# Transformer layer with two attention branches and product-key expert feed-forward

A Trainium2 kernel in Tile, and a series of changes to it. Each change is traced through the code, then its result is given.

The kernel runs one layer over nine 128-row tiles, taken in the two groups of `GROUPS`; tile 8 holds the sampled rows, which also attend to cached keys and values. For each of eight units it projects keys, queries and values, runs `prompt` or `decode` attention, and passes the keys and values of tiles 0 to 2 to the second group through `kT_d` and `v_d`. Routing then picks 128 experts per row. Tiles 8, 0, 1 and 2 fetch their experts' rows one at a time with indirect DMAs in `gather_steps`, while tiles 3 to 7 run all 16384 experts as dense matmuls, with weights from `G_d`. Pools hand out slots by tag, and the framework derives the semaphore waits between conflicting accesses to tiles from the recorded reads and writes.

## The inputs

The reference program's inputs, by name, type and shape:

~~~text
x_prompt: float32 [1, 1024, 1024]
x_sample: float32 [8, 16, 1024]
cache_a_k: float32 [1, 8, 2048, 8, 64]
cache_a_v: float32 [1, 8, 2048, 8, 64]
cache_a_logf: float32 [1, 8, 2048, 8]
cache_b_k: float32 [1, 8, 512, 8, 64]
cache_b_v: float32 [1, 8, 512, 8, 64]
p_prompt: float32 [1, 1, 1024, 256]
p_sample: float32 [1, 8, 16, 256]
g_mix: float32 [1, 1024]
w_in: float32 [1, 1024, 5128]
b_f: float32 [1, 8]
qn_a: float32 [1, 64]
kn_a: float32 [1, 64]
qn_b: float32 [1, 64]
kn_b: float32 [1, 64]
rel_bias_b: float32 [1, 8, 257]
w_up_a: float32 [1, 512, 1024]
w_up_b: float32 [1, 512, 1024]
w_out: float32 [1, 1024, 1024]
g_ffn: float32 [1, 1024]
peer_wq: float32 [1, 1024, 1024]
peer_subkeys: float32 [1, 8, 2, 128, 64]
peer_u: float32 [1, 16384, 1024]
peer_v: float32 [1, 16384, 1024]
g_ple: float32 [1, 1024]
w_ple_gate: float32 [1, 1024, 1024]
w_ple_proj: float32 [1, 256, 1024]
~~~

## The kernel

This version passes the check below. Parts that the changes do not touch are left out, as marked.

~~~python
import math
from contextlib import ExitStack
import concourse.bass as bass
import concourse.tile as tile
from concourse import mybir
from concourse.masks import make_identity
F32 = mybir.dt.float32
F32R = mybir.dt.float32r
BF = mybir.dt.bfloat16
I32 = mybir.dt.int32
U32 = mybir.dt.uint32
AF = mybir.ActivationFunctionType
OP = mybir.AluOpType
AX = mybir.AxisListType
PSUM = bass.MemoryType.PSUM
P = 128
D = 1024
NT = 9
TS = 8
BIG = 1.0e30
EPS = 1e-6
GROUPS = ([8, 0, 1, 2], [3, 4, 5, 6, 7])
DENSE = (3, 4, 5, 6, 7)
PRE = tuple(range(3, 128, 4)) + tuple(range(1, 128, 32))
KC = 15
NP = 4
SM = 6
PB = (2, 2)
SETUP = -1500
SC = 3
NH = (6, 5)
RING = 4
GD = 2
SR = 2
UNITS = (4, 0, 1, 5, 2, 6, 3, 7)
LOW = -1000000
# ... lines 37 to 39 left out
FILL = -300000
MID = (-500000, 0)
def build(tc, I, O, dbg=None, stop=None):
    nc = tc.nc
    top = ExitStack()
    def pool(stack, name, bufs=1, **kw):
        return stack.enter_context(tc.tile_pool(name=name, bufs=bufs, reuse_waits="tile", **kw))
# ... lines 47 to 50 left out
    def psum(stack, nb, ns, w):
        nonlocal psb, psz, pss
        psb = pool(stack, f"psb{w}", nb, space=PSUM)
        psz = pool(stack, f"psz{w}", 2, space=PSUM)
        pss = pool(stack, f"pss{w}", ns, space=PSUM)
        wide[0] = w
    def sbank(name):
        return pss.tile([P, wide[0]], F32, tag="s2", name=name)
    small = pool(top, "small", SM)
    gat = steps = None
    def bank(name, w=512):
        return psb.tile([P, 512], F32, tag="b1", name=name)
    def zbank(name):
        return psz.tile([P, 512], F32, tag="z", name=name)
    def evac(out, in_):
        nc.scalar.copy(out, in_)
    ident = const.tile([P, P], F32, name="ident")
    make_identity(nc, ident)
    ident_b = const.tile([P, P], BF, name="ident_b")
    nc.vector.tensor_copy(ident_b, ident)
    half = const.tile([P, 8], F32, name="half")
    nc.vector.memset(half, -0.5)
    m_diag = const.tile([P, P], BF, name="m_diag")
    m_corner = const.tile([P, 64], BF, name="m_corner")
    nc.vector.memset(m_corner[0:64, :], 0.0)
    nc.vector.memset(m_corner[64:128, :], BIG)
    m_new = [const.tile([P, P], BF, name=f"m_new{s}") for s in range(2)]
    m_blk = [const.tile([P, P], BF, name=f"m_blk{s}") for s in range(2)]
    sel_p = const.tile([P, 8, P], F32R, name="sel_p")
    qn = const.tile([P, 2], F32, name="qn")
    kn = const.tile([P, 2, P], F32, name="kn")
    bfv = const.tile([P, 8], F32, name="bfv")
    rb0 = const.tile([P, 8], F32, name="rb0")
    def const_loads():
        nc.sync.dma_start(qn, I["qn"])
        nc.vector.tensor_scalar(qn, qn, -0.125, None, op0=OP.mult)
        nc.sync.dma_start(kn, I["kn"].rearrange("(o a) c -> o a c", o=1).broadcast_to([P, 2, P]))
        nc.sync.dma_start(bfv, I["b_f"].rearrange("(o a) -> o a", o=1).broadcast_to([P, 8]))
        nc.sync.dma_start(rb0, I["rb0"].rearrange("(o a) -> o a", o=1).broadcast_to([P, 8]))
    lf_d = dram.tile([8, P], F32, name="lf_d")
    kT_d = dram.tile([8, P, 1024], F32, name="kT_d")
    v_d = dram.tile([8, P, 8, P], F32, name="v_d")
# ... lines 93 to 96 left out
    def wpools(stack, name, w, ns, nh):
        nonlocal wst, whl
        wmax[0] = w
        wst = pool(stack, f"wst{name}", ns)
        whl = pool(stack, f"whl{name}", nh)
    carry = act.tile([40, 1], F32, name="carry")
    cP = act.tile([P, 1024], F32R, name="cP")
    ones = act.tile([P, 1], F32, name="ones")
    nc.vector.memset(ones, 1.0)
    def setup_masks(dec):
        sel_s = dec.tile([P, 8, P], F32R, name="sel_s", bufs=1)
        def tmp(name):
            return dec.tile([P, 512], F32, tag="kc", name=name, bufs=KC)
# ... lines 110 to 113 left out
        def keep(out, in_, pattern, fill, base, cm):
            nc.gpsimd.affine_select(out, in_, pattern=pattern, compare_op=OP.is_ge, fill=fill,
                                    base=base, channel_multiplier=cm)
# ... lines 117 to 155 left out
    def wload(src, nk, w, name, extra=None, eng=None):
        out = []
        tot = w + (8 if extra is not None else 0)
        for k0 in range(0, nk, 2):
            n = min(2, nk - k0)
            st = wst.tile([P, 2, wmax[0]], F32, tag="st", name=f"{name}s{k0}")
# ... lines 162 to 164 left out
            hi = whl.tile([P, 2, wmax[0]], F32R, tag="hi", name=f"{name}h{k0}")
            lo = whl.tile([P, 2, wmax[0]], F32R, tag="lo", name=f"{name}l{k0}")
# ... lines 167 to 171 left out
    def mm3(out, lh, ll, ws, a=0, b=None, first=True, last=True):
        nk = len(ws)
        for k, (wh, wl) in enumerate(ws):
            nc.tensor.matmul(out, lh[:, k, :], wh[:, a:b], start=first and k == 0, stop=False)
            nc.tensor.matmul(out, lh[:, k, :], wl[:, a:b], start=False, stop=False)
            nc.tensor.matmul(out, ll[:, k, :], wh[:, a:b], start=False, stop=last and k == nk - 1)
    def rstd_of(ss, n, w, name):
        r = small.tile([P, 8], F32, tag="rstd", name=f"{name}r")
        nc.vector.tensor_scalar(r[:, 0:w], ss, 1.0 / n, EPS, op0=OP.mult, op1=OP.add)
        nc.gpsimd.tensor_tensor(r[:, 0:w], r[:, 0:w], half[:, 0:w], op=OP.pow)
        return r[:, 0:w]
# ... lines 183 to 197 left out
    def norm_phase(g, tiles, aT):
# ... lines 199 to 201 left out
        for t in tiles:
            xs.append(row.tile([P, D], F32, tag="x", name=f"x{t}", bufs=len(tiles) if g == 0 else 2))
            nc.sync.dma_start(xs[-1], I["x"][t * P:(t + 1) * P, :])
            if len(xs) == 1:
                gm = row.tile([P, D], F32, name=f"gm{g}", bufs=1)
# ... lines 207 to 209 left out
        for n, t in enumerate(tiles):
            x = xs[n]
            sq = row.tile([P, D], F32, tag="sq", name=f"sq{t}")
            ss = small.tile([P, 8], F32, tag="ss", name=f"ss{t}")
            nc.scalar.activation(sq, x, AF.Square, accum_out=ss[:, 0:1])
            r = rstd_of(ss[:, 0:1], D, 1, f"n1{t}")
            nc.vector.scalar_tensor_tensor(sq, x, r, gm, op0=OP.mult, op1=OP.mult)
            transposed(aT, sq, n * P, f"n1{t}")
        rs.close()
    def attention_phase(g, tiles, aT, yT):
        st = ExitStack()
        nts = len(tiles)
        aTh, aTl = aT
        npr = max([t + 1 for t in tiles if t != TS] + [0])
        slot = {t: t for t in range(npr)}
        slot[TS] = npr
        WK = npr * P
        pmax[0] = WK
        wpools(st, f"u{g}", 392, 2, NH[g])
        at = pool(st, f"at{g}", 2)
        dec = pool(st, f"dec{g}", 2) if TS in tiles else None
        if dec is not None:
            with tc.high_priority(offset=SETUP):
                decode.sel = setup_masks(dec)
        fl = at.tile([P, nts, 8], F32, name=f"fl{g}", bufs=1)
        pending = []
        def load_unit(u):
# ... lines 237 to 239 left out
            kT = at.tile([P, WK], F32, tag="kT", name=f"kT{g}{u}")
            vU = at.tile([P, npr + (TS in tiles), P], F32, tag="vU", name=f"vU{g}{u}")
            hi = min(x for x in tiles if x != TS)
            if hi > 0:
                lo = 0 if br == 0 else max(0, hi - 4)
                if lo < hi:
                    nc.sync.dma_start(kT[:, lo * P:hi * P], kT_d[u, :, lo * P:hi * P])
                    nc.sync.dma_start(vU[:, lo:hi, :], v_d[u, :, lo:hi, :])
            Dn = None
            if br == 1:
                Dn = at.tile([P, 2, 256], F32, tag="Dn", name=f"Dn{g}{u}")
                nc.sync.dma_start(Dn, I["biasP"][u - 4])
                for h in range(2):
                    hh = 2 * (u - 4) + h
                    nc.vector.tensor_scalar(Dn[:, h, :], Dn[:, h, :], rb0[:, hh:hh + 1], -1.0,
                                            op0=OP.subtract, op1=OP.mult)
                    nc.vector.memset(Dn[0:64, h, 192:256], BIG)
            return ws, kT, vU, Dn
        def project(u, n, t, ws, kT, vU, Dn):
            br = u // 4
# ... lines 260 to 263 left out
            if u == UNITS[0]:
                nc.vector.tensor_tensor(fl[:, n, :], z[:, 384:392], bfv, op=OP.add)
            kq = at.tile([P, 256], F32, tag="kq", name=f"kq{nm}", bufs=3 if g == 0 else 2)
            ss = small.tile([P, 8], F32, tag="ss", name=f"ssz{nm}")
            for h in range(4):
                nc.scalar.activation(kq[:, 64 * h:64 * h + 64], z[:, 64 * h:64 * h + 64], AF.Square, accum_out=ss[:, h:h + 1])
            r = rstd_of(ss[:, 0:4], 64, 4, f"kq{nm}")
            nc.vector.tensor_tensor(kq.rearrange("p (h c) -> p h c", h=4), z[:, 0:256].rearrange("p (h c) -> p h c", h=4),
                                    r.unsqueeze(2).broadcast_to([P, 4, 64]), op=OP.mult)
            nc.vector.tensor_tensor(kq[:, 0:P], kq[:, 0:P], kn[:, br, :], op=OP.mult)
            vt = vU[:, slot[t], :]
            nc.scalar.copy(vt, z[:, 256:384])
            if br == 0:
                rows = slice(t * P, (t + 1) * P)
                ko, vo, cu = O["kA"], O["vA"], u
            elif t >= 4:
                rows = slice((t - 4) * P, (t - 3) * P)
                ko, vo, cu = O["kB"], O["vB"], u - 4
            else:
                ko = None
            if ko is not None:
                nc.sync.dma_start(ko[rows, cu * P:(cu + 1) * P], kq[:, 0:P])
                nc.sync.dma_start(vo[rows, cu * P:(cu + 1) * P], vt)
            tp = bank(f"tp{nm}")
            nc.tensor.transpose(tp[:, 0:P], kq[:, 0:P], ident)
            nc.tensor.transpose(tp[:, P:2 * P], kq[:, P:2 * P], ident)
            qp = at.tile([P, 2, P], F32, tag="qp", name=f"qp{nm}", bufs=2 * nts if g == 0 else nts + 1)
            nc.gpsimd.memset(qp, 0.0)
            if t == TS:
                kTs = at.tile([P, P], F32, tag="kTs", name=f"kTs{nm}")
                nc.scalar.copy(kTs, tp[:, 0:P])
                q4 = qp.rearrange("p a c -> p (a c)").rearrange("p (b h i) -> p b h i", b=8, h=2)
                for h in range(2):
                    s = slice(64 * h, 64 * h + 64)
                    nc.scalar.activation(q4[s, :, h, :], tp[s, P:2 * P].rearrange("p (b i) -> p b i", i=16),
                                         AF.Copy, scale=qn[s, br:br + 1])
                pending.append(decode(u, br, qp, kTs, vU[:, slot[TS], :], n, at, dec, yT))
            else:
                nc.scalar.copy(kT[:, t * P:(t + 1) * P], tp[:, 0:P])
                for h in range(2):
                    s = slice(64 * h, 64 * h + 64)
                    nc.scalar.activation(qp[s, h, :], tp[s, P:2 * P], AF.Copy, scale=qn[s, br:br + 1])
                if g < len(GROUPS) - 1:
                    nc.sync.dma_start(kT_d[u, :, t * P:(t + 1) * P], kT[:, t * P:(t + 1) * P])
                    nc.sync.dma_start(v_d[u, :, t, :], vt)
                pending.append([lambda: prompt(g, u, br, t, n, qp, kT, vU, Dn, at, yT)])
        def order(p):
            if TS not in tiles:
                return p
            d = p[tiles.index(TS)]
            r = [x for i, x in enumerate(p) if i != tiles.index(TS)]
            out = [[d[0]], [r[0][0], d[1]], [r[1][0], d[2]], [r[2][0], d[3]]]
            return out
        last = []
        for u in UNITS:
# ... lines 319 to 326 left out
            if u == UNITS[0]:
                logf(g, tiles, fl, at, dec)
        for l in last:
            for f in l:
                f()
        return st
    def logf(g, tiles, fl, at, dec):
        n = len(tiles)
        a = fl.rearrange("p n h -> p (n h)")
        w = n * 8
        l = [at.tile([P, 40], F32, name=f"lg{g}{i}", bufs=1) for i in range(6)]
        u_, w_, d_, e_, r_, t_ = (x[:, 0:w] for x in l)
        nc.scalar.activation(u_, a, AF.Abs)
        nc.scalar.activation(u_, u_, AF.Exp, scale=-1.0)
        nc.vector.tensor_scalar(w_, u_, 1.0, None, op0=OP.add)
        nc.vector.tensor_scalar(d_, w_, -1.0, None, op0=OP.add)
        nc.scalar.activation(w_, w_, AF.Ln)
        nc.vector.tensor_scalar(e_, d_, 0.0, None, op0=OP.is_equal)
        nc.vector.tensor_tensor(d_, d_, e_, op=OP.add)
        nc.vector.reciprocal(r_, d_)
        nc.vector.tensor_tensor(t_, w_, u_, op=OP.mult)
        nc.vector.tensor_tensor(t_, t_, r_, op=OP.mult)
        nc.vector.tensor_tensor(e_, e_, u_, op=OP.mult)
        nc.vector.tensor_tensor(t_, t_, e_, op=OP.add)
        nc.vector.tensor_scalar(w_, a, 0.0, None, op0=OP.min)
        l40 = at.tile([P, n, 40], F32, name=f"l40{g}", bufs=1)
# ... lines 353 to 357 left out
        lT = at.tile([P, pmax[0] // P, P], F32, tag="pT", name=f"lT{g}", bufs=PB[pmax[0] > 512]) if pmax[0] // P >= n else None
        lT = at.tile([P, n, P], F32, name=f"lT{g}", bufs=1) if lT is None else lT
        lT = lT[0:40, 0:n, :]
        for i, t in enumerate(tiles):
            ps = bank(f"lt{g}{t}")
            nc.tensor.transpose(ps[0:40, 0:P], l40[:, i, :], ident)
            nc.scalar.copy(lT[:, i, :], ps[0:40, 0:P])
        for i, t in enumerate(tiles):
            nc.sync.dma_start(O["lf"][:, t * P:(t + 1) * P], lT[0:8, i, :])
        pt = [t for t in tiles if t != TS]
        if pt:
            i0 = tiles.index(pt[0])
# ... lines 370 to 372 left out
            c32 = at.tile([P, pmax[0]], F32, tag="p", name=f"c32{g}", bufs=PB[pmax[0] > 512])[0:40, 0:c1 - c0]
            nc.vector.tensor_tensor_scan(c32, ones[0:40, :].broadcast_to([40, c1 - c0]),
                                         lT[:, i0:i0 + len(pt), :].rearrange("p n c -> p (n c)"),
                                         0.0 if c0 == 0 else carry, op0=OP.mult, op1=OP.add)
            if g == 0:
                nc.vector.tensor_copy(carry, c32[:, c1 - c0 - 1:c1 - c0])
            nc.scalar.copy(cP[0:40, c0:c1], c32)
            nc.vector.tensor_tensor(cP[32:40, c0:c1], c32[32:40, :], cP[32:40, c0:c1].bitcast(F32), op=OP.subtract)
        if TS in tiles:
            i = tiles.index(TS)
            nc.sync.dma_start(lf_d, lT[0:8, i, :])
            cs = dec.tile([P, 2176], F32, tag="N", name="cs")
            for q in range(2):
                nc.sync.dma_start(cs[64 * q:64 * q + 64, 0:2048], I["lfA"])
                nc.sync.dma_start(cs[64 * q:64 * q + 64, 2048:2064], lf_d.rearrange("h (b i) -> b h i", i=16))
            nc.vector.tensor_tensor_scan(cs[:, 0:2064], ones.broadcast_to([P, 2064]), cs[:, 0:2064], 0.0, op0=OP.mult, op1=OP.add)
            cS = dec.tile([P, 2064], F32R, name="cS", bufs=1)
            nc.scalar.copy(cS, cs[:, 0:2064])
# ... lines 391 to 393 left out
    def softmax_rows(N, n, nmin, at, name):
        p = at.tile([P, pmax[0]], F32, tag="p", name=f"p{name}", bufs=PB[pmax[0] > 512])
        sm = small.tile([P, 2], F32, tag="sm", name=f"sm{name}")
        nc.scalar.activation(p[:, 0:n], N, AF.Exp, bias=nmin, scale=-1.0, accum_out=sm[:, 0:1])
        nc.vector.reciprocal(sm[:, 1:2], sm[:, 0:1])
        nc.scalar.mul(p[:, 0:n], p[:, 0:n], sm[:, 1:2])
        return p
    def prompt(g, u, br, t, n, qp, kT, vU, Dn, at, yT):
        nm = f"{g}{u}{t}"
        nk = t + 1 if br == 0 else min(t, 4) + 1
        k0 = t + 1 - nk
        W = nk * P
        po = bank(f"po{nm}")
        both = W <= 512 and wide[0] == 1024
        for h in range(2):
            if h == 0 or not both:
                N2 = sbank(f"N{nm}{h}")
            N = N2[:, 512 * h:512 * h + 512] if both else N2
            for c0 in range(0, W, 512):
                c1 = min(W, c0 + 512)
                last = c1 == W
                rhs = kT[:, k0 * P + c0:k0 * P + c1]
                if br == 0:
                    nc.tensor.matmul(N[:, c0:c1], qp[:, h, :], rhs, start=True, stop=False)
                    nc.tensor.matmul(N[:, c0:c1], sel_p[:, 2 * u + h, :], cP[:, c0:c1], start=False, stop=not last)
                    if last:
                        nc.tensor.matmul(N[:, W - P:W], ident_b, m_diag, start=False, stop=True)
                else:
                    corner = nk == 5 and c0 == 0
                    nc.tensor.matmul(N[:, c0:c1], qp[:, h, :], rhs, start=True, stop=not corner)
                    if corner:
                        nc.tensor.matmul(N[:, 0:64], ident_b, m_corner, start=False, stop=True)
            mn = small.tile([P, 2], F32, tag="mn", name=f"mn{nm}{h}")
            if br == 0:
                nc.vector.tensor_reduce(mn[:, 0:1], N[:, 0:W], axis=AX.X, op=OP.min)
                m = mn[:, 0:1]
            else:
                v = min(256, W)
                if W > v:
                    nc.vector.tensor_reduce(mn[:, 0:1], N[:, 0:W - v], axis=AX.X, op=OP.min)
                nc.vector.tensor_tensor_reduce(N[:, W - v:W], N[:, W - v:W], Dn[:, h, 256 - v:256], 1.0,
                                               mn[:, 0:1] if W > v else 3.0e38, OP.add, OP.min, mn[:, 1:2])
                m = mn[:, 1:2]
            p = softmax_rows(N[:, 0:W], W, m, at, f"{nm}{h}")
            pT = at.tile([P, pmax[0] // P, P], F32, tag="pT", name=f"pT{nm}{h}", bufs=PB[pmax[0] > 512])
            for j0 in range(0, nk, 4):
                j1 = min(nk, j0 + 4)
                ps = bank(f"pt{nm}{h}{j0}")
                for j in range(j0, j1):
                    nc.tensor.transpose(ps[:, (j - j0) * P:(j - j0 + 1) * P], p[:, j * P:(j + 1) * P], ident)
                evac(pT[:, j0:j1, :], ps[:, 0:(j1 - j0) * P].rearrange("p (j c) -> p j c", c=P))
            for j in range(nk):
                nc.tensor.matmul(po[64 * h:64 * h + 64, 0:P], vU[:, k0 + j, 64 * h:64 * h + 64], pT[:, j, :],
                                 start=j == 0, stop=j == nk - 1)
        nc.scalar.copy(yT[:, u, n * P:(n + 1) * P], po[:, 0:P])
    def decode(u, br, qp, kTs, vU, n, at, dec, yT):
        uu = u % 4
        L = 2048 if br == 0 else 512
        nj = L // P
        nk = nj + 1
        W = L + P
        q3 = qp.rearrange("p a c -> p (a c)").rearrange("p (b q) -> p b q", b=8)
        state = {}
        def scores(s):
            nm = f"d{u}{s}"
            N = dec.tile([P, 2176], F32, tag="N", name=f"N{nm}")
            mn = small.tile([P, 8], F32, tag="mnd", name=f"mn{nm}", bufs=2)
            kc = []
            for b4 in range(4):
                b = 4 * s + b4
                if br == 0:
                    parts = []
                    for q in range(4):
                        kt = dec.tile([P, 512], F32, tag="kc", name=f"kc{nm}{b4}{q}", bufs=KC)
                        nc.sync.dma_start(kt, I["kA"][b, uu, :, q * 512:(q + 1) * 512])
                        parts.append(kt)
                else:
                    kt = dec.tile([P, 512], F32, tag="kc", name=f"kc{nm}{b4}", bufs=KC)
# ... lines 472 to 474 left out
            if br == 1:
                bs = dec.tile([P, 528], F32, tag="bs", name=f"bs{nm}", bufs=1)
# ... lines 477 to 507 left out
            sm = small.tile([P, 2], F32, tag="smd", name=f"sm{nm}", bufs=3)
# ... lines 509 to 512 left out
        def outputs(s):
            nm = f"d{u}{s}"
            N, sm = state[s]
            pT = dec.tile([P, 17, P], F32, tag="pT", name=f"pT{nm}", bufs=1)
# ... lines 517 to 523 left out
            for j0 in range(0, nk, 4):
                vcs = []
                for b4 in range(4):
# ... lines 527 to 529 left out
                    vc = dec.tile([P, 4, P], F32, tag="kc", name=f"vc{nm}{b4}{j0}", bufs=KC)
# ... lines 531 to 537 left out
            ob = dec.tile([P, P], F32, tag="ob", name=f"ob{nm}")
# ... lines 539 to 546 left out
    h1_d = [dram.tile([P, D], F32, name=f"h1_d{t}") for t in range(NT)]
    n2_d = [dram.tile([P, D], F32, name=f"n2_d{t}") for t in range(NT)]
    rt_d = [dram.tile([3, P, P], F32, name=f"rt_d{t}") for t in range(NT)]
    DT = list(DENSE)
    TD = len(DT) * P
    NC = TD // 64
    G_d = dram.tile([NC, P, P, 64], F32, name="G_d")
    h2_d = [dram.tile([P, D], F32, name=f"h2_d{t}") for t in range(NT)]
    ge_d = dram.tile([len(PRE), P, TD], F32, name="ge_d")
    def merge_phase(g, tiles, ym, aT, yT):
# ... lines 557 to 563 left out
        mrow = [mr.tile([P, D], F32, name=f"mr{g}{n}", bufs=1) for n in range(nts)]
        for cg in range(2):
            cs = slice(cg * 512, cg * 512 + 512)
            for br in range(2):
                ws = wload(I["wg"][cg, :, :, br * 512:br * 512 + 512], 8, 512, f"wg{g}{cg}{br}")
                up = mg.tile([P, 4, 512], F32, tag="up", name=f"up{g}{cg}{br}", bufs=2 if g == 0 else 1)
                nc.sync.dma_start(up, I["wup"][cg, :, 4 * br:4 * br + 4, :])
                for n, t in enumerate(tiles):
# ... lines 572 to 574 left out
                    tg = mg.tile([P, 512], F32, tag="tg", name=f"tg{g}{cg}{br}{t}", bufs=3)
# ... lines 576 to 590 left out
        gf = mg.tile([P, D], F32, name=f"gf{g}", bufs=1)
        nc.sync.dma_start(gf, I["gv"][1:2, :].broadcast_to([P, D]))
        for cg in range(2):
            cs = slice(cg * 512, cg * 512 + 512)
            ws = wload(I["wout"][cg], 8, 512, f"wo{g}{cg}")
            for n, t in enumerate(tiles):
                ns = slice(n * P, n * P + P)
                xr = mg.tile([P, 512], F32, tag="xr", name=f"xr{g}{cg}{t}", bufs=3)
# ... lines 599 to 602 left out
        for n, t in enumerate(tiles):
            nc.sync.dma_start(h1_d[t], mrow[n])
            n2 = mg.tile([P, D], F32, tag="n2", name=f"n2{g}{t}", bufs=4)
            ss = small.tile([P, 8], F32, tag="ss", name=f"ss2{t}")
# ... lines 607 to 612 left out
    def route_phase(g, tiles, aT, first=None):
# ... lines 614 to 621 left out
        iota16 = r2.tile([P, 1, 16], BF, name=f"iota16{g}")
        nc.gpsimd.iota(iota16, pattern=[[0, 1], [1, 16]], base=0, channel_multiplier=0,
                       allow_small_or_imprecise_dtypes=True)
        skbd = rt.tile([P, 8, 256], F32, name=f"skbd{g}", bufs=1)
# ... lines 626 to 629 left out
        T = nts * P
        nsp = -(-T // 512)
        Nw = T // nsp
        tops = [r2.tile([P, 16, 16], F32, name=f"tops{g}{n}") for n in range(nts)]
        topi = [r2.tile([P, 16, 16], mybir.dt.uint16, name=f"topi{g}{n}") for n in range(nts)]
        for h in range(8):
            sg = wst.tile([P, 8, P], F32, tag="st", name=f"wq{g}{h}s")
            nc.sync.dma_start(sg, I["wq"][h])
            hi = whl.tile([P, 8, P], F32R, tag="hi", name=f"wq{g}{h}h")
            lo = whl.tile([P, 8, P], F32R, tag="lo", name=f"wq{g}{h}l")
            nc.scalar.copy(hi, sg)
            lo_eng.tensor_tensor(lo, sg, hi.bitcast(F32), op=OP.subtract)
            qT = rt.tile([P, T], F32, tag="qT", name=f"qT{g}{h}")
# ... lines 643 to 650 left out
            for n, t in enumerate(tiles):
                ps = bank(f"sc{g}{h}{t}")
                nc.tensor.matmul(ps[:, 0:256], qT[:, n * P:(n + 1) * P], skbd[:, h, :], start=True, stop=True)
                sc = r2.tile([P, 256], F32, tag="sc", name=f"sc{g}{h}{t}", bufs=SC)
# ... lines 655 to 665 left out
    def topk16(v, i, x):
        nc.vector.max(v[:, 0:8], x)
        nc.vector.max_index(i[:, 0:8], v[:, 0:8], x)
        nc.vector.match_replace(x, v[:, 0:8], x, -3.0e38)
        nc.vector.max(v[:, 8:16], x)
        nc.vector.max_index(i[:, 8:16], v[:, 8:16], x)
    def route_tile(rt, iota16, tops, topi, nm, t):
        s4 = tops.rearrange("p (h q) k -> p h q k", q=2)
        cs = rt.tile([P, 8, 80], F32, tag="cs", name=f"cs{nm}")
# ... lines 675 to 680 left out
        bv = rt.tile([P, 8, 16], F32, tag="bv", name=f"bv{nm}")
        bp = rt.tile([P, 8, 16], U32, tag="bp", name=f"bp{nm}")
        for h in range(8):
            topk16(bv[:, h, :], bp[:, h, :], cs[:, h, :])
        gt = rt.tile([P, 8, 16], F32, tag="gt", name=f"gt{nm}", bufs=1)
        sm = small.tile([P, 8], F32, tag="gs", name=f"gs{nm}", bufs=2)
        nc.vector.tensor_tensor(gt, bv, bv[:, :, 0:1].broadcast_to([P, 8, 16]), op=OP.subtract)
        nc.scalar.activation(gt, gt, AF.Exp)
        nc.vector.tensor_reduce(sm, gt, axis=AX.X, op=OP.add)
        nc.vector.reciprocal(sm, sm)
        nc.vector.tensor_tensor(gt, gt, sm.unsqueeze(2).broadcast_to([P, 8, 16]), op=OP.mult)
        bpf = bp.rearrange("p h k -> p (h k)")
        ri = rt.tile([P, 2, P], U32, tag="ri", name=f"ri{nm}")
        nc.vector.tensor_scalar(ri[:, 0, :], bpf, 3, None, op0=OP.logical_shift_right)
        nc.vector.tensor_scalar(ri[:, 1, :], bpf, 7, None, op0=OP.bitwise_and)
        rf = rt.tile([P, 2, P], F32, tag="rf", name=f"rf{nm}")
        nc.vector.tensor_copy(rf, ri)
        r, c = rf[:, 0, :], rf[:, 1, :]
        e = rt.tile([P, 3, P], F32, tag="e", name=f"e{nm}")
        e8, e9, tt = e[:, 0, :], e[:, 1, :], e[:, 2, :]
        nc.vector.tensor_scalar(e8, r, 8.0, 8.0, op0=OP.is_equal, op1=OP.mult)
        nc.vector.tensor_scalar(e9, r, 9.0, None, op0=OP.is_equal)
        ab = rt.tile([P, 2, P], BF, tag="ab", name=f"ab{nm}")
        nc.vector.scalar_tensor_tensor(tt, c, -1.0, e9, op0=OP.add, op1=OP.mult)
        nc.vector.tensor_tensor(r, r, tt, op=OP.add)
        nc.vector.tensor_tensor(ab[:, 0, :], r, e8, op=OP.subtract)
        nc.vector.tensor_tensor(tt, c, e9, op=OP.mult)
        nc.vector.tensor_tensor(tt, c, tt, op=OP.subtract)
        nc.vector.tensor_tensor(ab[:, 1, :], tt, e8, op=OP.add)
        ib = rt.tile([P, 16, 16], BF, tag="ib", name=f"ib{nm}")
        nc.vector.tensor_copy(ib, topi)
        i4 = ib.rearrange("p (h q) k -> p h q k", q=2)
        ij = rt.tile([P, 2, P], F32, tag="ij", name=f"ij{nm}", bufs=1)
        for q in range(2):
            for hf in range(2):
                hs = slice(64 * hf, 64 * hf + 64)
                oh = rt.tile([P, 64, 16], BF, tag="oh", name=f"oh{nm}{q}{hf}", bufs=2)
# ... lines 718 to 720 left out
                nc.vector.tensor_tensor(o4, o4, i4[:, 4 * hf:4 * hf + 4, q, :].unsqueeze(2).broadcast_to([P, 4, 16, 16]),
                                        op=OP.mult)
                for w in (8, 4, 2):
                    nc.vector.tensor_tensor(oh[:, :, 0:w], oh[:, :, 0:w], oh[:, :, w:2 * w], op=OP.add)
                nc.vector.tensor_tensor(ij[:, q, hs], oh[:, :, 0], oh[:, :, 1], op=OP.add)
        if t in DENSE:
            for k, src in enumerate((ij[:, 0, :], ij[:, 1, :], gt.rearrange("p h k -> p (h k)"))):
                nc.sync.dma_start(rt_d[t][k], src)
            return None
        gi = gat.tile([P, P], I32, tag="gi", name=f"gi{t}", bufs=4)
        gg = gat.tile([P, P], F32, tag="gg", name=f"gg{t}", bufs=4)
        nc.vector.scalar_tensor_tensor(gi, ij[:, 0, :], 128.0, ij[:, 1, :], op0=OP.mult, op1=OP.add)
        nc.vector.tensor_copy(gg, gt.rearrange("p h k -> p (h k)"))
        return gi, gg
    def gather_steps(tiles, res):
        for t in tiles:
            gi, gg = res[t]
            n2 = gat.tile([P, D], F32, tag="gn2", name=f"gn2{t}", bufs=1)
            nc.sync.dma_start(n2, n2_d[t])
            ya = gat.tile([P, D], F32, tag="gya", name=f"gya{t}", bufs=1)
            nc.sync.dma_start(ya, h1_d[t])
            hid = gat.tile([P, P], F32, tag="hid", name=f"hid{t}", bufs=1)
            for k in range(2 * P):
                r = gat.tile([P, D], F32, tag="ring", name=f"{'uv'[k // P]}{t}_{k % P}", bufs=RING)
                kk = k % P
                nc.gpsimd.indirect_dma_start(out=r, out_offset=None, in_=I["pu" if k < P else "pv"],
                                             in_offset=bass.IndirectOffsetOnAxis(ap=gi[:, kk:kk + 1], axis=0))
                if k < P:
                    nc.vector.scalar_tensor_tensor(r, r, 1.0, n2, op0=OP.mult, op1=OP.mult, accum_out=hid[:, kk:kk + 1])
                else:
                    nc.vector.scalar_tensor_tensor(ya, r, hid[:, kk:kk + 1], ya, op0=OP.mult, op1=OP.add)
                if k == P - 1:
                    nc.scalar.activation(hid, hid, AF.Gelu_apprx_tanh)
                    nc.vector.tensor_tensor(hid, hid, gg, op=OP.mult)
                if k == 2 * P - 1:
                    nc.sync.dma_start(h2_d[t], ya)
                yield
    def gathers(n, after=None):
        with ExitStack() as e:
            e.enter_context(tc.high_priority(offset=LOW))
            if after is not None:
                e.enter_context(tc.issue_after(after.ins))
            for _ in range(n):
                next(steps, None)
    def ple_phase(hp, gtiles, dtiles, yacc, aTd):
# ... lines 766 to 769 left out
        TG = len(gtiles) * P
        aTg = (ga.tile([P, 8, TG], F32R, name="aTgh"), ga.tile([P, 8, TG], F32R, name="aTgl"))
        gp = pl.tile([P, D], F32, name="gp", bufs=1)
        nc.sync.dma_start(gp, I["gv"][2:3, :].broadcast_to([P, D]))
        wpp = pl.tile([P, 2, 2, 512], F32, name="wpp", bufs=1)
# ... lines 775 to 780 left out
        for t, n, aT, h2 in items:
            if h2 is None:
                h2 = hp.tile([P, D], F32, tag="s", name=f"h2{t}", bufs=3)
                nc.sync.dma_start(h2, h2_d[t])
            n3 = hp.tile([P, D], F32, tag="s", name=f"n3{t}", bufs=3)
            ss = small.tile([P, 8], F32, tag="ss", name=f"ss3{t}")
# ... lines 787 to 790 left out
        for cg in range(2):
            cs = slice(cg * 512, cg * 512 + 512)
            ws = wload(I["wpg"][cg], 8, 512, f"wp{cg}")
            for t, n, aT, h2 in items:
                ns = slice(n * P, n * P + P)
                pT = pl.tile([P, 2, P], F32, tag="pT", name=f"ppT{cg}{t}")
                nc.sync.dma_start(pT, I["pT"][:, :, t * P:(t + 1) * P])
                if h2 is None:
                    hr = pl.tile([P, 512], F32, tag="hr", name=f"hr{cg}{t}")
# ... lines 800 to 804 left out
                tg = pl.tile([P, 512], F32, tag="tg", name=f"tgp{cg}{t}")
# ... lines 806 to 813 left out
    def expand_phase():
        st = ExitStack()
        ex = pool(st, "ex", 2)
        W = 8
        iota = ex.tile([P, W, P], BF, name="iota", bufs=1)
        nc.gpsimd.iota(iota, pattern=[[0, W], [1, P]], base=0, channel_multiplier=0, allow_small_or_imprecise_dtypes=True)
        iota_i = ex.tile([P, P, W], BF, name="iota_i", bufs=1)
        nc.gpsimd.iota(iota_i, pattern=[[1, P], [0, W]], base=0, channel_multiplier=0, allow_small_or_imprecise_dtypes=True)
        def prepare(t):
            src = ex.tile([P, 3, P], F32, tag="src", name=f"src{t}")
            nc.sync.dma_start(src, rt_d[t].rearrange("k p c -> p k c"))
            ps = bank(f"rT{t}")
            for k in range(3):
                nc.tensor.transpose(ps[:, k * P:(k + 1) * P], src[:, k, :], ident)
            rb = ex.tile([P, 2, P], BF, tag="rb", name=f"rb{t}")
            nc.scalar.copy(rb, ps[:, 0:2 * P].rearrange("p (k c) -> p k c", k=2))
            gT = ex.tile([P, P], F32, tag="gT", name=f"gT{t}")
            nc.scalar.copy(gT, ps[:, 2 * P:3 * P])
            return rb, gT
        ready = prepare(DT[0])
        for n, t in enumerate(DT):
            rb, gT = ready
            for c0 in range(0, P, W):
                if c0 % 64 == 0:
                    stage = ex.tile([P, P, 64], F32, tag="stage", name=f"stage{t}{c0}")
                cw = slice(c0, c0 + W)
                oa = ex.tile([P, P, W], BF, tag="oa", name=f"oa{t}_{c0}")
                ga = ex.tile([P, W, P], F32, tag="ga", name=f"ga{t}_{c0}")
                ob = ex.tile([P, W, P], F32, tag="obb", name=f"obb{t}_{c0}")
# ... lines 843 to 863 left out
    def split(out_h, out_l, src, eng):
        nc.scalar.copy(out_h, src)
        return eng.tensor_tensor(out_l, src, out_h.bitcast(F32), op=OP.subtract)
    def hidden(dn, ge, j, n2h, n2l, eng, pre=False):
        us = dn.tile([P, D], F32, tag="s", name=f"us{j}", bufs=3).rearrange("p (k i) -> p k i", k=8)
        nc.sync.dma_start(us, I["uT"][j])
        uh = dn.tile([P, 8, P], F32R, tag="uh", name=f"uh{j}")
        ul = dn.tile([P, 8, P], F32R, tag="ul", name=f"ul{j}")
# ... lines 872 to 884 left out
    def hidden_phase(dn, n2h, n2l):
        with tc.high_priority(offset=FILL):
            for q, j in enumerate(PRE):
                ge = dn.tile([P, TD], F32, tag="ge", name=f"gp{j}")
                hidden(dn, ge, j, n2h, n2l, nc.gpsimd, True)
                nc.sync.dma_start(ge_d[q], ge)
    def dense_phase(hp, yacc, n2h, n2l):
        st = ExitStack()
        dn = pool(st, "dn", 2)
        GR = 4
        def weights(j):
            if j % 2 == 0:
                weights.gj = dn.tile([P, NC, 2, 64], F32, tag="gj", name=f"gj{j}", bufs=2)
                nc.sync.dma_start(weights.gj, G_d[:, :, j:j + 2, :].rearrange("c i j t -> i c j t"))
            gj = weights.gj[:, :, j % 2, :]
            ge = hp.tile([P, TD], F32, tag="ge", name=f"ge{j}")
# ... lines 901 to 904 left out
            ge3 = ge.rearrange("p (c t) -> p c t", t=64)
            nc.vector.tensor_tensor(ge3, ge3, gj, op=OP.mult)
            wh = dn.tile([P, TD], F32R, tag="wh", name=f"wh{j}", bufs=5)
            wl = dn.tile([P, TD], F32R, tag="wl", name=f"wl{j}", bufs=5)
            gathers(G1 if j in PRE else G2, split(wh, wl, ge, nc.vector))
            return wh, wl
        def values(j):
            vs = dn.tile([P, D], F32, tag="s", name=f"vs{j}", bufs=SR)
            nc.sync.dma_start(vs, I["pv"].rearrange("(i j) d -> j i d", j=P)[j])
            vh = dn.tile([P, D], F32R, tag="vh", name=f"vh{j}", bufs=4)
            vl = dn.tile([P, D], F32R, tag="vl", name=f"vl{j}", bufs=4)
            split(vh, vl, vs, nc.vector)
            return vh, vl
        def down(grp, jn):
            for n in range(len(DT)):
                ns = slice(n * P, n * P + P)
                py = sbank(f"py{jn}{n}")
                for q, (vh, vl, wh, wl) in enumerate(grp):
                    a, z = q == 0, q == len(grp) - 1
                    for hf in range(2):
                        c = slice(512 * hf, 512 * hf + 512)
                        nc.tensor.matmul(py[:, c], wh[:, ns], vh[:, c], start=a, stop=False)
                        nc.tensor.matmul(py[:, c], wh[:, ns], vl[:, c], start=False, stop=False)
                        nc.tensor.matmul(py[:, c], wl[:, ns], vh[:, c], start=False, stop=z)
                nc.vector.tensor_tensor(yacc[n], yacc[n], py, op=OP.add)
        ws = [weights(0)]
        for j in range(0, P, GR):
            vs = []
            for q in range(j, j + GR):
                vs.append(values(q))
                if q + 1 < P:
                    ws.append(weights(q + 1))
            if j == 0:
                for n, t in enumerate(DT):
                    nc.sync.dma_start(yacc[n], h1_d[t])
            down([v + w for v, w in zip(vs, ws)], j)
            ws = ws[GR:]
        st.close()
    def drain(g, tiles, aT):
        ym = ExitStack()
        ypp = pool(ym, f"yt{g}")
        yT = ypp.tile([P, 8, len(tiles) * P], F32, name=f"yT{g}")
        attention_phase(g, tiles, aT, yT).close()
        if stop == "att":
            for n, t in enumerate(tiles):
                nc.sync.dma_start(dbg["yT"][:, :, t * P:(t + 1) * P], yT[:, :, n * P:(n + 1) * P])
            ym.close()
            return
        merge_phase(g, tiles, ym, aT, yT)
    def pair(stack, g, n, **kw):
        p = pool(stack, f"aT{g}", **kw)
        return tuple(p.tile([P, 8, n * P], F32R, name=f"aT{q}{g}") for q in "hl")
    A, B = GROUPS
# ... lines 958 to 982 left out
    if stop is None or stop == "full":
# ... lines 984 to 991 left out
        yacc = [dp.tile([P, D], F32, name=f"yacc{t}") for t in DT]
# ... lines 993 to 1000 left out
INS = {
# ... lines 1002 to 1005 left out
    "sk": (2, 64, 8, 128), "wpg": (2, 128, 8, 512), "wpp": (2, 128, 2, 512), "pT": (128, 2, 1152),
    "pu": (16384, 1024), "pv": (16384, 1024), "uT": (128, 128, 8, 128),
}
OUTS = {"y": (1152, 1024), "kA": (1152, 512), "vA": (1152, 512), "lf": (8, 1152), "kB": (640, 512), "vB": (640, 512)}
def layout(i):
# ... lines 1011 to 1015 left out
    for br in range(2):
        o = 0 if br == 0 else 1544
        for u in range(4):
            s = slice(u * 128, u * 128 + 128)
            q, k, v = (w[:, o + 512 * j:o + 512 * j + 512][:, s] for j in range(3))
            units.append(np.concatenate([k, q, v], axis=1).reshape(8, 128, 384).transpose(1, 0, 2))
    x = np.concatenate([a["x_prompt"][0], a["x_sample"].reshape(128, 1024)])
    rb = a["rel_bias_b"][0]
    ip = np.maximum(np.arange(256)[None, :] - np.arange(128)[:, None], 0)
    bp = rb[:, ip].reshape(4, 2, 128, 256).transpose(0, 2, 1, 3)
    js = np.clip(np.arange(528)[None, :] - 384 - np.arange(16)[:, None], 0, 256)
    def kcache(x):
        b, n = x.shape[1:3]
        return x[0].reshape(b, n, 4, 128).transpose(0, 2, 3, 1)
    def vcache(x):
        b, n = x.shape[1:3]
        return x[0].reshape(b, n // 128, 128, 4, 128).transpose(0, 3, 2, 1, 4)
    def cols(m):
        return m.reshape(m.shape[0] // 128, 128, m.shape[1]).transpose(1, 0, 2)
    def halves(m):
        return np.stack([cols(m[:, 512 * g:512 * g + 512]) for g in range(2)])
    out = {
        "x": x, "gv": np.stack([a["g_mix"][0], a["g_ffn"][0], a["g_ple"][0]]),
        "wu": np.stack(units), "wfl": w[:, 1536:1544].reshape(8, 128, 8).transpose(1, 0, 2),
        "qn": np.stack([np.tile(a["qn_a"][0], 2), np.tile(a["qn_b"][0], 2)], axis=1),
        "kn": np.stack([np.tile(a["kn_a"][0], 2), np.tile(a["kn_b"][0], 2)]),
        "b_f": a["b_f"][0], "rb0": rb[:, 0], "biasP": bp, "biasS": rb[:, js],
        "lfA": a["cache_a_logf"][0].transpose(0, 2, 1).reshape(64, 2048),
        "kA": kcache(a["cache_a_k"]), "vA": vcache(a["cache_a_v"]),
        "kB": kcache(a["cache_b_k"]), "vB": vcache(a["cache_b_v"]),
# ... lines 1046 to 1050 left out
        "wq": np.stack([cols(a["peer_wq"][0][:, 128 * h:128 * h + 128]) for h in range(8)]),
        "sk": a["peer_subkeys"][0].transpose(1, 3, 0, 2),
        "pT": np.concatenate([a["p_prompt"][0, 0], a["p_sample"][0].reshape(128, 256)]).reshape(1152, 2, 128).transpose(2, 1, 0),
        "pu": a["peer_u"][0], "pv": a["peer_v"][0],
        "uT": a["peer_u"][0].reshape(128, 128, 8, 128).transpose(1, 3, 2, 0),
    }
    return {k: c(v) for k, v in out.items()}
def kernel(**inputs):
    import numpy as np
# ... lines 1060 to 1064 left out
    for k, shape in INS.items():
        arrays[f"in_{k}"] = lay[k]
        ins[k] = nc.dram_tensor(f"in_{k}", shape, F32, kind="ExternalInput").ap()
    for k, shape in OUTS.items():
        outs[k] = nc.dram_tensor(f"out_{k}", shape, F32, kind="ExternalOutput").ap()
# ... lines 1070 to 1072 left out
    o = {k: np.asarray(r[f"out_{k}"]) for k in OUTS}
    lf = np.ascontiguousarray(o["lf"].T)
    def heads(a, *lead):
        return a.reshape(1, *lead, 8, 64)
    return (
        o["y"][:1024].reshape(1, 1024, 1024), o["y"][1024:].reshape(8, 16, 1024),
        heads(o["kA"][:1024], 1, 1024), heads(o["vA"][:1024], 1, 1024), lf[:1024].reshape(1, 1, 1024, 8),
        heads(o["kB"][:512], 1, 512), heads(o["vB"][:512], 1, 512),
        heads(o["kA"][1024:], 8, 16), heads(o["vA"][1024:], 8, 16), lf[1024:].reshape(1, 8, 16, 8),
        heads(o["kB"][512:], 8, 16), heads(o["vB"][512:], 8, 16),
    )
~~~

## The check

Each version is built for the chip and then run in the instruction-level simulator with its race detector on. The run must end, and the outputs must be finite and agree with the reference within bounds. A version can fail by a data race (a PSUM bank conflict among them), a semaphore race, a deadlock, NaN or inf, wrong values, a read of memory that it has not written, or a refusal by the build. The simulator fills memory that was never written with NaN and refuses most reads of bytes that still belong to an earlier tile. Tile gives a tile its slot at its first write; tiles of one tag take their slots in the order in which the code first writes them, while other ready work may be reordered; a deadlock over slots is found when the kernel is built.

## Change 1, to the kernel above

~~~diff
--- before.py
+++ after.py
@@ -729,7 +729,7 @@
             return None
         gi = gat.tile([P, P], I32, tag="gi", name=f"gi{t}", bufs=4)
         gg = gat.tile([P, P], F32, tag="gg", name=f"gg{t}", bufs=4)
-        nc.vector.scalar_tensor_tensor(gi, ij[:, 0, :], 128.0, ij[:, 1, :], op0=OP.mult, op1=OP.add)
+        nc.vector.scalar_tensor_tensor(gi, ij[:, 1, :], 128.0, ij[:, 0, :], op0=OP.mult, op1=OP.add)
         nc.vector.tensor_copy(gg, gt.rearrange("p h k -> p (h k)"))
         return gi, gg
     def gather_steps(tiles, res):
@@ -910,7 +910,7 @@
             return wh, wl
         def values(j):
             vs = dn.tile([P, D], F32, tag="s", name=f"vs{j}", bufs=SR)
-            nc.sync.dma_start(vs, I["pv"].rearrange("(i j) d -> j i d", j=P)[j])
+            nc.sync.dma_start(vs, I["pv"][j * P:(j + 1) * P, :])
             vh = dn.tile([P, D], F32R, tag="vh", name=f"vh{j}", bufs=4)
             vl = dn.tile([P, D], F32R, tag="vl", name=f"vl{j}", bufs=4)
             split(vh, vl, vs, nc.vector)
@@ -1034,6 +1034,8 @@
         return m.reshape(m.shape[0] // 128, 128, m.shape[1]).transpose(1, 0, 2)
     def halves(m):
         return np.stack([cols(m[:, 512 * g:512 * g + 512]) for g in range(2)])
+    def j_major(m):
+        return m.reshape(128, 128, 1024).transpose(1, 0, 2).reshape(16384, 1024)
     out = {
         "x": x, "gv": np.stack([a["g_mix"][0], a["g_ffn"][0], a["g_ple"][0]]),
         "wu": np.stack(units), "wfl": w[:, 1536:1544].reshape(8, 128, 8).transpose(1, 0, 2),
@@ -1051,7 +1053,7 @@
         "wq": np.stack([cols(a["peer_wq"][0][:, 128 * h:128 * h + 128]) for h in range(8)]),
         "sk": a["peer_subkeys"][0].transpose(1, 3, 0, 2),
         "pT": np.concatenate([a["p_prompt"][0, 0], a["p_sample"][0].reshape(128, 256)]).reshape(1152, 2, 128).transpose(2, 1, 0),
-        "pu": a["peer_u"][0], "pv": a["peer_v"][0],
+        "pu": j_major(a["peer_u"][0]), "pv": j_major(a["peer_v"][0]),
         "uT": a["peer_u"][0].reshape(128, 128, 8, 128).transpose(1, 3, 2, 0),
     }
     return {k: c(v) for k, v in out.items()}
~~~

The change stores `pu` and `pv` in j-major row order on the host, swaps the roles of the two halves of `ij` in `gi`, and makes `values` load one contiguous block of rows. Two things are to be checked: whether `gi` names the row at which `j_major` placed each expert in both tables, and whether partition i of `vs` holds the expert that row i of `wh` and `wl` weights.

`j_major` reshapes a table to (128, 128, 1024) and swaps the first two axes, so expert `i * 128 + j` moves to row `j * 128 + i`; `layout` applies it to `pu` and `pv` alike. Before the diff `gi` was 128 times `ij[:, 0, :]` plus `ij[:, 1, :]` against tables in expert order, so half 0 is i and half 1 is j. The new line gives `j * 128 + i`, at most 16383, exact in the fp32 arithmetic of VectorE. `gather_steps` uses that one `gi` for `pu` while `k < P` and for `pv` afterwards, so both gathers fetch the chosen expert.

`values(j)` reads rows `j * P` to `(j + 1) * P`, so partition i receives row `j * 128 + i`, which is expert `i * 128 + j`. The view "(i j) d -> j i d" delivered that same expert to partition i. `weights` loads `G_d` as "i c j t", with i on partitions, and multiplies it into `ge3`, from which `wh` and `wl` are split. `uT` still comes from `a["peer_u"][0]` in its own order. `down` therefore contracts matching experts.

Verdict: it passes the check.

Result: the version passed the check.

## Change 2, on top of change 1

~~~diff
--- before.py
+++ after.py
@@ -729,7 +729,7 @@
             return None
         gi = gat.tile([P, P], I32, tag="gi", name=f"gi{t}", bufs=4)
         gg = gat.tile([P, P], F32, tag="gg", name=f"gg{t}", bufs=4)
-        nc.vector.scalar_tensor_tensor(gi, ij[:, 1, :], 128.0, ij[:, 0, :], op0=OP.mult, op1=OP.add)
+        nc.vector.scalar_tensor_tensor(gi, ij[:, 0, :], 128.0, ij[:, 1, :], op0=OP.mult, op1=OP.add)
         nc.vector.tensor_copy(gg, gt.rearrange("p h k -> p (h k)"))
         return gi, gg
     def gather_steps(tiles, res):
~~~

The change computes `gi` as 128 times `ij[:, 0, :]` plus `ij[:, 1, :]`, and leaves the host layout and `values` as they are. Two things are to be checked: whether the block that `values` loads for j holds the experts that `weights(j)` weights, and whether `gi` names the row at which `j_major` placed each chosen expert in `pu` and `pv`.

`values` copies rows `j * P` to `(j + 1) * P` of a `pv` that `j_major` reordered, so partition i gets row `j * 128 + i`, where expert `i * 128 + j` stands. `weights(j)` multiplies `ge3` by a `gj` whose partition index is the i of `G_d`, and `wh` and `wl` are split from that product. The dense half pairs equal experts.

`route_tile` returns None for tiles in `DENSE`, so `gi` serves tiles 8, 0, 1 and 2. In the version it starts from, `gi` is `ij[:, 1, :]` times 128 plus `ij[:, 0, :]`, the row `j * 128 + i` that `j_major` gave to expert (i, j). The new line yields `i * 128 + j`, and that row holds expert `j * 128 + i`. For i = 1 and j = 2 it names row 130, where expert 257 stands instead of expert 130.

Every index stays within 16384 rows, so each gather is legal. Except where i equals j, `hid` is formed from the wrong `pu` row, scaled by the chosen expert's gate `gg`, and applied to the wrong `pv` row in `ya`. All four gathered tiles come out wrong.

Verdict: it gives wrong values.

Result: the version gave wrong values.

~~~text
output 0 (1, 1024, 1024): relative error 7.105e-01 (under 2e-2 is asked for); farthest at (0, 360, 134): -35.461509704589844 for 3.6843502521514893
output 1 (8, 16, 1024): relative error 1.175e+00 (under 2e-2 is asked for); farthest at (4, 10, 89): -3.2148900032043457 for 32.81970977783203
output 2 (1, 1, 1024, 8, 64): relative error 3.397e-07 (under 2e-2 is asked for); farthest at (0, 0, 949, 2, 27): -6.206370830535889 for -6.206379413604736
output 3 (1, 1, 1024, 8, 64): relative error 3.969e-07 (under 2e-2 is asked for); farthest at (0, 0, 907, 1, 0): 8.335149765014648 for 8.335159301757812
output 4 (1, 1, 1024, 8): relative error 8.640e-07 (under 2e-2 is asked for); farthest at (0, 0, 420, 7): -4.229600429534912 for -4.229607105255127
[cut]
~~~

## Change 3, to the kernel above

~~~diff
--- before.py
+++ after.py
@@ -910,7 +910,7 @@
             return wh, wl
         def values(j):
             vs = dn.tile([P, D], F32, tag="s", name=f"vs{j}", bufs=SR)
-            nc.sync.dma_start(vs, I["pv"].rearrange("(i j) d -> j i d", j=P)[j])
+            nc.sync.dma_start(vs, I["pv"][j * P:(j + 1) * P, :])
             vh = dn.tile([P, D], F32R, tag="vh", name=f"vh{j}", bufs=4)
             vl = dn.tile([P, D], F32R, tag="vl", name=f"vl{j}", bufs=4)
             split(vh, vl, vs, nc.vector)
~~~

The change makes `values` load rows `j * P` to `(j + 1) * P` of `pv` in place of the strided rows of the rearranged view. Two things are to be checked: whether partition i of `vs` holds the expert whose weight stands in row i of `wh` and `wl`, and whether `gi` in `gather_steps` and `values` assume the row order in which `layout` stores `pv`.

`weights(j)` loads `G_d[:, :, j:j + 2, :]` rearranged to "i c j t" and picks slice `j % 2`, so partition i of `gj`, and of the `wh` and `wl` split from `ge`, carries the weight of expert `i * 128 + j`. `layout` passes `"pv": a["peer_v"][0]` unchanged, so expert e stands in row e. The new load puts row `j * 128 + i` on partition i. For j = 2 and i = 1 the weight belongs to expert 130, but `vs` holds expert 257. The two agree only at i = j, which is one partition in 128 for each j.

`gi` is 128 times `ij[:, 0, :]` plus `ij[:, 1, :]`, which is `i * 128 + j`, so `gather_steps` reads `pu` and `pv` in the stored order. Tiles 8, 0, 1 and 2 therefore get their own experts, while `values` alone assumes a j-major table.

The block has the right shape and every byte is written, so nothing stops it. `down` multiplies each weight with another expert's row and adds the sums to `yacc` for tiles 3 to 7, so prompt rows 384 to 1023 are wrong.

Verdict: it gives wrong values.

Result: the version gave wrong values.

~~~text
output 0 (1, 1024, 1024): relative error 9.132e-01 (under 2e-2 is asked for); farthest at (0, 631, 512): 22.5655517578125 for -18.585691452026367
output 1 (8, 16, 1024): relative error 1.004e-05 (under 2e-2 is asked for); farthest at (3, 4, 969): -1.4002879858016968 for -1.3983736038208008
output 2 (1, 1, 1024, 8, 64): relative error 3.397e-07 (under 2e-2 is asked for); farthest at (0, 0, 949, 2, 27): -6.206370830535889 for -6.206379413604736
output 3 (1, 1, 1024, 8, 64): relative error 3.969e-07 (under 2e-2 is asked for); farthest at (0, 0, 907, 1, 0): 8.335149765014648 for 8.335159301757812
output 4 (1, 1, 1024, 8): relative error 8.640e-07 (under 2e-2 is asked for); farthest at (0, 0, 420, 7): -4.229600429534912 for -4.229607105255127
[cut]
~~~

## Change 4, on top of change 1

~~~diff
--- before.py
+++ after.py
@@ -1053,7 +1053,7 @@
         "wq": np.stack([cols(a["peer_wq"][0][:, 128 * h:128 * h + 128]) for h in range(8)]),
         "sk": a["peer_subkeys"][0].transpose(1, 3, 0, 2),
         "pT": np.concatenate([a["p_prompt"][0, 0], a["p_sample"][0].reshape(128, 256)]).reshape(1152, 2, 128).transpose(2, 1, 0),
-        "pu": j_major(a["peer_u"][0]), "pv": j_major(a["peer_v"][0]),
+        "pu": a["peer_u"][0], "pv": a["peer_v"][0],
         "uT": a["peer_u"][0].reshape(128, 128, 8, 128).transpose(1, 3, 2, 0),
     }
     return {k: c(v) for k, v in out.items()}
~~~

The change passes `pu` and `pv` from the host in their original row order, while `gi` and `values` keep their present row arithmetic. Two things are to be checked: whether the rows that `gi` names in `pu` and `pv` are those of the chosen experts, and whether the contiguous block loaded into `vs` for j matches the experts that `wh` and `wl` weight.

`gi` is 128 times `ij[:, 1, :]` plus `ij[:, 0, :]`, that is `j * 128 + i` for a chosen expert `i * 128 + j`. In the version it starts from, `j_major` had put that expert in exactly that row. With `a["peer_u"][0]` and `a["peer_v"][0]` passed straight through, expert e stands in row e, so the index now names expert `j * 128 + i`. For i = 1 and j = 2 the gather takes row 2 * 128 + 1 = 257, while expert 130 was chosen. `hid` and `ya` of tiles 8, 0, 1 and 2 are built from wrong rows of both tables.

`values(j)` puts row `j * P + i` on partition i, which is now expert `j * 128 + i`. `gj` is read from `G_d` with i on partitions, so row i of `wh` and `wl` weights expert `i * 128 + j`. `down` contracts the two over i and pairs unlike experts wherever i differs from j, for tiles 3 to 7.

All indices remain below 16384 and all shapes match, so both paths finish. Every one of the nine tiles receives a wrong feed-forward sum.

Verdict: it gives wrong values.

Result: the version gave wrong values.

~~~text
output 0 (1, 1024, 1024): relative error 1.157e+00 (under 2e-2 is asked for); farthest at (0, 631, 512): 22.5655517578125 for -18.585691452026367
output 1 (8, 16, 1024): relative error 1.175e+00 (under 2e-2 is asked for); farthest at (4, 10, 89): -3.2148900032043457 for 32.81970977783203
output 2 (1, 1, 1024, 8, 64): relative error 3.397e-07 (under 2e-2 is asked for); farthest at (0, 0, 949, 2, 27): -6.206370830535889 for -6.206379413604736
output 3 (1, 1, 1024, 8, 64): relative error 3.969e-07 (under 2e-2 is asked for); farthest at (0, 0, 907, 1, 0): 8.335149765014648 for 8.335159301757812
output 4 (1, 1, 1024, 8): relative error 8.640e-07 (under 2e-2 is asked for); farthest at (0, 0, 420, 7): -4.229600429534912 for -4.229607105255127
[cut]
~~~

## Change 5, to the kernel above

~~~diff
--- before.py
+++ after.py
@@ -304,8 +304,8 @@
                     s = slice(64 * h, 64 * h + 64)
                     nc.scalar.activation(qp[s, h, :], tp[s, P:2 * P], AF.Copy, scale=qn[s, br:br + 1])
                 if g < len(GROUPS) - 1:
-                    nc.sync.dma_start(kT_d[u, :, t * P:(t + 1) * P], kT[:, t * P:(t + 1) * P])
-                    nc.sync.dma_start(v_d[u, :, t, :], vt)
+                    nc.scalar.dma_start(kT_d[u, :, t * P:(t + 1) * P], kT[:, t * P:(t + 1) * P])
+                    nc.scalar.dma_start(v_d[u, :, t, :], vt)
                 pending.append([lambda: prompt(g, u, br, t, n, qp, kT, vU, Dn, at, yT)])
         def order(p):
             if TS not in tiles:
@@ -363,7 +363,7 @@
             nc.tensor.transpose(ps[0:40, 0:P], l40[:, i, :], ident)
             nc.scalar.copy(lT[:, i, :], ps[0:40, 0:P])
         for i, t in enumerate(tiles):
-            nc.sync.dma_start(O["lf"][:, t * P:(t + 1) * P], lT[0:8, i, :])
+            nc.scalar.dma_start(O["lf"][:, t * P:(t + 1) * P], lT[0:8, i, :])
         pt = [t for t in tiles if t != TS]
         if pt:
             i0 = tiles.index(pt[0])
~~~

The change issues the stores to `kT_d`, `v_d` and `O["lf"]` from the scalar queue instead of the sync queue. Two things are to be checked: whether the second group's loads from `kT_d` and `v_d` in `load_unit` wait for those stores to complete, and whether the slots of `kT`, `vU` and `lT` stay held until the stores have read them.

In the first group the three prompt tiles store columns 0 to 383 of `kT_d[u]` and blocks 0 to 2 of `v_d[u]`. In the second group `hi` is 3 and `lo` is 0 for either `br`, so `load_unit` reads exactly those; in the first group `hi` is 0 and nothing is loaded. Both buffers come from `dram.tile`, so the stores are recorded as writers and the loads wait for their completion semaphores. The Trainium skill, page "DMA: Bandwidth & Descriptors", states that a shared queue does not order dependent DMAs, so the new queue removes no ordering.

`kT`, `vt` and `lT` are written by `nc.scalar.copy`, and each store waits for that copy and counts among the accessors that the tile's release depends on. In the second group `lT` takes one of two `pT` slots, since 8 is at least 5; a later `pT` write there waits for the five `lf` stores, which need only the earlier copies, so no circle arises. In the first group 3 is below 4 and `lT` has its own slot. Every transfer is float32 to float32.

Verdict: it passes the check.

Result: the version passed the check.
